# A change to a kernel

A Trainium2 kernel in raw Bass. Each change is traced through the code before it is run; then its result is given, and at the end why.

## The inputs

From the reference program:

~~~python
D_MODEL = 1024
BATCH = 1
SEQ = 256
DEPTH = 1
GLA_HEADS = 4
GLA_DK = 128
GLA_DV = 256
GLA_RANK = 16
GLA_TAU = 16.0
GLA_CHUNK = 64
MOBA_HEADS = 8
MOBA_DH = 64
MOBA_BLOCK = 256
MOBA_TOPK = 3
MOBA_Q_CHUNK = 16
REL_BUCKETS = 32
REL_MAX_DIST = 128
D_FF = 2816
CONV_W = 3
EPS = 1e-6
N_BRANCHES = 2
NEG_INF = -1e30
GLA_QK_W = GLA_HEADS * GLA_DK
GLA_V_W = GLA_HEADS * GLA_DV
MOBA_W = MOBA_HEADS * MOBA_DH
IN_SPLITS = (GLA_QK_W, GLA_QK_W, GLA_V_W, GLA_V_W, GLA_RANK, MOBA_W, MOBA_W, MOBA_W, N_BRANCHES * D_MODEL)
D_IN = 2 * GLA_QK_W + 2 * GLA_V_W + GLA_RANK + 3 * MOBA_W + N_BRANCHES * D_MODEL
D_MIX = D_MODEL
SB_HEADS = 8
SB_HEAD_DIM = 64
SB_WIDTH = SB_HEADS * SB_HEAD_DIM
POOL_WINDOWS = (2, 4, 8, 16)
POOL_GROUPS = len(POOL_WINDOWS)
POOL_WIDTH = D_MIX - SB_WIDTH
POOL_GROUP_DIM = POOL_WIDTH // POOL_GROUPS
IN_PROJ_COLS = 3 * SB_WIDTH + POOL_WIDTH
Q_BLOCK = 128
N_MEM = 256
MEM_HEADS = 4
MEM_HEAD_DIM = D_MODEL // MEM_HEADS
N_EXPERTS = 32
TOP_K = 4
def setup_inputs(seed=0):
    out = dict(first_inputs(seed))
    for name, value in second_inputs(seed + 1).items():
        if name != "x":
            out[name + "_2"] = value
    for name, value in third_inputs(seed + 2).items():
        if name != "x":
            out[name + "_3"] = value
    return out
def setup_inputs(seed=0):
    import zlib
    import numpy as np
    out = dict(_drawn_inputs(seed))
    spreads = {}
    factors = {'g_mem_q_2': 3.033,
     'b_expert_in_2': 5.637,
     'b_expert_out_2': 5.234,
     'l0_ffn1_norm_3': 3.948,
     'l0_a_q_norm_3': 8.0,
     'l0_a_k_norm_3': 8.0,
     'l0_idx_k_norm_3': 4.017,
     'l0_b_q_norm_3': 6.838,
     'l0_b_k_norm_3': 7.09,
     'l0_b_lq1_3': 3.402,
     'l0_b_lk1_3': 4.471,
     'l0_b_subln_3': 5.632,
     'l0_mem_norm_3': 8.0,
     'l0_mem_src_norm_3': 8.0,
     'l0_mem_q_norm_3': 8.0,
     'l0_mem_k_norm_3': 8.0,
     'l0_ffn2_norm_3': 7.668,
     'l1_ffn1_norm_3': 8.0,
     'l1_mix_norm_3': 8.0,
     'l1_c_q_norm_3': 8.0,
     'l1_c_k_norm_3': 8.0,
     'l1_c_rel_bias_3': 2.872,
     'l1_mem_norm_3': 8.0,
     'l1_mem_src_norm_3': 8.0,
     'l1_mem_q_norm_3': 8.0,
     'l1_mem_k_norm_3': 8.0,
     'l1_ffn2_norm_3': 28.255}
    for name, (base, spread) in spreads.items():
        noise = np.random.default_rng([zlib.crc32(name.encode()), seed]).standard_normal(out[name].shape)
        drawn = base * np.exp(spread * noise) if base else spread * noise
        out[name] = jnp.asarray(drawn.astype(out[name].dtype))
    for name, factor in factors.items():
        out[name] = (out[name] * factor).astype(out[name].dtype)
    return out
~~~

## The kernel

This version passes the check below. Parts that the changes do not touch are left out, as marked.

~~~python
import math
from contextlib import ExitStack
import numpy as np
import concourse.bass as bass
from concourse import mybir
F32 = mybir.dt.float32
ALU = mybir.AluOpType
ACT = mybir.ActivationFunctionType
AX_X = mybir.AxisListType.X
P = 128
T = 256
D = 1024
KT = D // P
CH = 4096
SLOTS = 5
PRE_SLOTS = 3
NEG = -1e30
FF = 2816
FT = FF // P
E = 32
LOT = 64
# ... lines 22 to 28 left out
    at, out = 0, {}
# ... lines 30 to 173 left out
        self.filled, self.emptied = filled, emptied
        self.fills, self.of = [0] * 8, {}
    def begin(self, pe, key, bank):
        n = self.fills[bank]
        if n:
            pe.wait_ge(self.emptied[bank], n)
        self.fills[bank] += 1
        self.of[key] = (bank, n)
        return bank
    def skip(self, bank, times):
        self.fills[bank] += times
    def wait_filled(self, eng, key):
        bank, n = self.of[key]
        eng.wait_ge(self.filled[bank], n + 1)
        return bank
    def wait_emptied(self, eng, key):
        bank, n = self.of[key]
        eng.wait_ge(self.emptied[bank], n + 1)
def build(nc, stream, small_d, const_d, onehot_d, x_d, mem2_d, mem3_d, b_down_d, tables_d, out_d):
    n_chunks = stream.shape[0]
    with ExitStack() as ctx:
        def sb(name, cols, parts=P):
            return ctx.enter_context(nc.sbuf_tensor(f"sb_{name}", [parts, cols], F32))
        WEIGHTS = sb("weights", SLOTS * CH + 2 * 1024 + KT * T)
        W = [WEIGHTS[:, s * CH:(s + 1) * CH] for s in range(SLOTS)]
        EX, TR, O = (WEIGHTS[:, SLOTS * CH + a:SLOTS * CH + b] for a, b in ((0, 1024), (1024, 2048), (2048, 4096)))
        X, H, SQ = sb("x", KT * T), sb("h", KT * T), sb("squares", KT * T)
        Q, K, R = sb("q", KT * T), sb("k", KT * T), sb("r", KT * T)
        V = sb("v", 3072)
        A = sb("a", 8192)
        RSTD, RSTD_X, BOTH_GAINS = sb("rstd", T + 2), sb("rstd_x", T), sb("both_gains", 18)
        ST, SM, REV = sb("stats", 64), sb("softmax_stats", 32), sb("reversal", P)
        NUMS = ctx.enter_context(nc.sbuf_tensor("sb_numbers", [P, 1 + 2 * MORE_LOTS], mybir.dt.int32))
        small, const = sb("small", N_SMALL), sb("const", N_CONST)
        PS = [ctx.enter_context(nc.psum_tensor(f"ps{b}", [P, 512], F32)) for b in range(8)]
        sems = {}
        def sem(name):
            if name not in sems:
                sems[name] = ctx.enter_context(nc.semaphore(name))
            return sems[name]
        banks = Banks([sem(f"bank{b}_filled") for b in range(8)], [sem(f"bank{b}_emptied") for b in range(8)])
        loaded = [sem(f"slot{s}_loaded") for s in range(SLOTS)]
        released = sem("chunks_released")
        def S(name, a=0, b=None):
            lo, hi = SMALL[name]
            return small[:, lo + a:hi if b is None else lo + b]
# ... lines 220 to 222 left out
        def tile(buf, i, n=1):
            return buf[:, i * T:(i + n) * T]
# ... lines 225 to 228 left out
        FACTOR, TOKEN_FACTOR = RSTD[:, 0:T], [RSTD[:, T + t:T + t + 1] for t in range(2)]
# ... lines 230 to 250 left out
        def norm_done(eng, name):
            norm_part(eng, name, norm_parts(name) - 1)
# ... lines 253 to 265 left out
        norm(dict(name="n_gla", src=O, n=8, group=2, mat=ones, inv=1 / 256, eps=eps6, gain=gain_of("gla_out"), dst=O))
# ... lines 267 to 271 left out
        norm(dict(name="n_sb", src=O, n=4, group=4, mat=ones, inv=1 / 512, eps=eps5, gain=gain_of("g_sb"), dst=O))
        norm(dict(name="n_pool", src=O[:, 4 * T:], n=4, group=4, mat=ones, inv=1 / 512, eps=eps5,
                  gain=gain_of("g_pool"), dst=O[:, 4 * T:]))
# ... lines 275 to 292 left out
        norm(dict(name="l0_nik", src=R[:, 4 * T:], n=1, group=1, mat=block64, inv=1 / 64, eps=eps6,
                  gain=lambda i: S("idx_k"), dst=R[:, 4 * T:]))
        norm(dict(name="l0_nsub", src=O[:, 4 * T:], n=4, group=1, mat=ones, inv=1 / 128, eps=eps6,
                  gain=gain_of("b_subln", False), dst=O[:, 4 * T:]))
# ... lines 297 to 331 left out
        GLA = dict(EP=A[:, 4096:5120], EN=A[:, 5120:6144], KE=A[:, 6144:7168], KTOK=A[:, 7168:8192],
# ... lines 333 to 343 left out
        SCALED = Q[:, 0:1024]
        STICK = T + P
        def stick(h, kind):
            at = (4 * (h % 2) + kind) * 512
# ... lines 348 to 355 left out
        PAIR = 2 * LOT
# ... lines 357 to 371 left out
        class Lots:
# ... lines 373 to 375 left out
            def sem(self, name):
                return sem(f"{self.tag}_{name}")
            def fill(self, i, bank, k):
                return i * PAIR_FILLS[bank] + (self.base[bank] + k)
            def wait_filled(self, eng, i, fill):
                eng.wait_ge(self.filled[fill[0]], self.fill(i, *fill) + 1)
            def wait_emptied(self, eng, i, fill):
                eng.wait_ge(self.emptied[fill[0]], self.fill(i, *fill) + 1)
# ... lines 384 to 394 left out
        COMBINED = [(Q[:, 0:1024], Q[:, 1024:2048], K[:, 0:1024]), (K[:, 1024:2048], O[:, 0:1024], O[:, 1024:2048])]
        TOKEN_SUMS, KEPT = [V[:, i * 512:(i + 1) * 512] for i in range(4)], [V[:, (8 + i) * T:(9 + i) * T] for i in range(4)]
# ... lines 397 to 400 left out
        BY_FEATURE = {"ka": (K, None), "qb": (Q[:, 4 * T:], 0.125), "kb": (K[:, 4 * T:], None), "ra": (R, None),
                      "u2": (R, None), "k2": (R[:, 4 * T:], None)}
        for l in ("l0", "l1"):
            PROJECTED[l] = [(f"{l}_q", 1), (f"{l}_k", 0), (f"{l}_k", 1), (f"{l}_v", 0), (f"{l}_v", 1)]
            BY_TOKEN[f"{l}_v"] = lambda t: V[:, t * 1024:(t + 1) * 1024]
            BY_FEATURE[f"{l}_q"], BY_FEATURE[f"{l}_k"] = (Q, None), (K, None)
        four = [O[:, 0:1024], O[:, 1024:2048], V[:, 2048:3072], EX[:, :]]
        spare = [W[PRE_SLOTS][:, i * 1024:(i + 1) * 1024] for i in range(4)]
        FOUR_SPARE = {"b1": spare, "b2": spare, "l0": four, "l1": four}
        SUMS_AT = {"b1": W[PRE_SLOTS + 1][:, 0:2048], "b2": W[PRE_SLOTS + 1][:, 0:2048], "l0": A[:, 6144:8192], "l1": R[:, 0:2048]}
        kept_early = [W[PRE_SLOTS + 1][:, 2048 + i * T:2048 + (i + 1) * T] for i in range(4)]
        kept_late = [TR[:, i * T:(i + 1) * T] for i in range(4)]
        PROJECT_KEPT = {"b1": kept_early, "b2": kept_early, "l0": kept_late, "l1": kept_late}
        BY_LOG = ("n_pool", "n_sb", "l0_nq", "l0_nk", "l1_nq", "l1_nk")
        SCALED_BEFORE, n_scaled = {}, 0
        for l in ("b1", "b2", "l0", "l1"):
# ... lines 417 to 420 left out
        def units_scaled(eng, name, n):
            eng.wait_ge(sem("units_scaled"), SCALED_BEFORE[name] + n)
# ... lines 423 to 428 stand in the diff
        DOWN_BANK = {1: 4, 5: 5, 2: 6, 6: 7, 4: 3, 3: 1, 7: 2}
        ACT_SUMS = [R[:, i * 1024:(i + 1) * 1024] for i in range(2)]
        PARTIAL = [V[:, 2048:2560], V[:, 2560:3072]]
        block = ctx.enter_context(nc.Block())
        @block.tensor
        def _(pe):
            chunk = [0]
            pending = [0]
            ring = [0]
# ... lines 438 to 464 left out
            def ring_bank(key):
                b = ring[0] % 4
                ring[0] += 1
                return banks.begin(pe, key, b)
            def fm(name, src, chunks, pairs=False, norm=None, between={}):
                for c in range(chunks):
                    w = next_chunk()
                    for u in range(2):
                        b = ring_bank((name, 2 * c + u))
                        for m in range(2):
                            col = m * 256 + u * P if pairs else (2 * u + m) * P
                            for k in range(KT):
                                if norm and c == u == m == 0 and k % 2 == 0:
                                    norm_part(pe, norm, k // 2)
                                if name == "qa" and c == u == m == 0 and k == 4:
                                    pe.wait_ge(loaded[0], 16)
                                ins = mm(PS[b][:, m * T:(m + 1) * T], w[:, k * 512 + col:k * 512 + col + P],
                                         src[k], k == 0, k == KT - 1)
                        ins.then_inc(banks.filled[b], 1)
                        if u:
                            end_chunk()
                        if 2 * c + u in between:
                            between[2 * c + u]()
# ... lines 488 to 517 left out
            def layer_memory_half(l, n):
                u, second = n // 2, n % 2
# ... lines 520 to 551 left out
            def down(name, src, before={}, between={}, ready=lambda k: None):
# ... lines 553 to 555 left out
                for c in range(-(-n // 4)):
# ... lines 557 to 564 left out
                    for k, m in order:
# ... lines 566 to 572 left out
                        if k in between and m == KT - 1:
                            between[k]()
                    end_chunk()
            def begin_norm(name):
                norm_number[name], squares_number[name] = norm_count[0], squares_count[0]
# ... lines 578 to 585 stand in the diff
                if name != "n_moe":
                    mm(PS[b][:, 0:T], ones, tile(SQ, 0), True, False, True)
                for t in range(2):
                    ins = mm(PS[b][:, T + t:T + t + 1], SQ[:, t * P:(t + 1) * P], ones[:, 0:1],
                             name == "n_moe" and t == 0, True, True)
                ins.then_inc(banks.filled[b], 1)
            def head_sums(name):
                begin_norm(name)
                b = ring_bank((name, 0))
                pe.wait_ge(sem("norm_squares"), squares_number[name] + 2)
                for i in range(4):
                    for t in range(2):
# ... lines 598 to 606 stand in the diff
                    ins = mm(PS[b][:, t * P:(t + 1) * P], ones, R[:, t * P:(t + 1) * P], True, True)
                ins.then_inc(banks.filled[b], 1)
            def sums(name):
# ... lines 610 to 612 left out
                for u in range(-(-groups // 2)):
                    b = ring_bank((name, u))
# ... lines 615 to 694 left out
            def values(name, a, h, probs, ready):
                b = banks.begin(pe, (name, "out", h), 7)
# ... lines 697 to 706 left out
            def seven_products(name, c):
                g = sevens[0]
                sevens[0] += 1
# ... lines 710 to 717 stand in the diff
                    return lambda k, m: w[:, (4 * k_half + k) * 512 + n_half * T + m * P:(4 * k_half + k) * 512 + n_half * T + m * P + P]
# ... lines 719 to 725 stand in the diff
                    for m in range(2):
                        for k in range(4):
# ... lines 728 to 733 stand in the diff
                    pe.wait_ge(sem("tokens_summed"), 4 * token_sets[0])
                pe.wait_ge(sem("combined"), 4 * n_combined + 4)
                product(fifth, combined(t1), summed(s1), begins=True).then_inc(sem("products"), 1)
                product(second, raw(1, 0), tokens(0, 1), begins=True, ends=True).then_inc(banks.filled[second], 1)
                pe.wait_ge(sem("kept"), 3 * g + 1)
                product(common, combined(t2), summed(s2)).then_inc(sem("products"), 1)
                product(fourth, combined(t4), tokens(1, 1), begins=True, ends=True).then_inc(banks.filled[fourth], 1)
                pe.wait_ge(sem("kept"), 3 * g + 2)
                product(fifth, raw(1, 1), summed(s4), ends=True).then_inc(banks.filled[fifth], 1)
                pe.wait_ge(sem("kept"), 3 * g + 3)
                product(common, raw(0, 1), summed(s3), ends=True).then_inc(banks.filled[common], 1)
                end_chunk()
            def project_seven(l, i, between=lambda: None):
# ... lines 747 to 751 left out
                seven_at[name, c], seven_number[name, c] = last_load[0], g
                n_combined = combined_number[name, c] = len(combined_number)
                t1, t2, t4 = project_buffers(l, i)
                s1, s2, s3, s4 = [SUMS_AT[l][:, j * 512:(j + 1) * 512] for j in range(4)]
                common, fifth, second, fourth = [banks.begin(pe, (name, role, c), 4 + j if i % 2 == 0 else 7 - j)
                                                 for j, role in enumerate(("common", "fifth", "second", "fourth"))]
                def raw(k_half, n_half):
                    at = lambda k: (4 * k_half + k) * 512 + n_half * T
# ... lines 760 to 762 left out
                def tokens(t_half, k_half):
                    at = lambda k: (4 * k_half + k) * T + t_half * P
# ... lines 765 to 777 left out
                product(common, raw(0, 0), tokens(0, 0), begins=True).then_inc(sem("products"), 1)
# ... lines 779 to 782 left out
                product(fifth, combined(t1), summed(s1), begins=True).then_inc(sem("products"), 1)
                product(second, raw(1, 0), tokens(0, 1), begins=True, ends=True).then_inc(banks.filled[second], 1)
                pe.wait_ge(sem("kept"), 3 * g + 1)
                product(common, combined(t2), summed(s2)).then_inc(sem("products"), 1)
                product(fourth, combined(t4), tokens(1, 1), begins=True, ends=True).then_inc(banks.filled[fourth], 1)
                pe.wait_ge(sem("kept"), 3 * g + 2)
                product(fifth, raw(1, 1), summed(s4), ends=True).then_inc(banks.filled[fifth], 1)
                between()
                pe.wait_ge(sem("kept"), 3 * g + 3)
                product(common, raw(0, 1), summed(s3), ends=True).then_inc(banks.filled[common], 1)
                end_chunk()
            def down_seven(name, ready):
                for c, tiles_ in enumerate(DOWN_TILES):
# ... lines 796 to 798 left out
                    half_n, first, last = len(tiles_) // 2, c == 0, c == len(DOWN_TILES) - 1
                    pe.wait_ge(sem(ready), tiles_[-1] + 1)
                    t1, t2, t4 = COMBINED[(c + 1) % 2]
                    s1, s2, s3, s4 = [ACT_SUMS[c % 2][:, i * T:(i + 1) * T] for i in range(4)]
                    def raw(k_half, n_half):
                        at = lambda k, m: (k_half * half_n + k) * D + n_half * 512 + m * P
# ... lines 805 to 807 left out
                    def tokens(t_half, k_half):
                        at = lambda k: (tiles_[0] + k_half * half_n + k) * T + t_half * P
# ... lines 810 to 1034 left out
            banks.wait_emptied(pe, ("vb", "common", 0))
# ... lines 1036 to 1038 left out
            pe.wait_ge(sem("gla_out"), 1)
            down("branch_a", tiles(O, 8))
            banks.wait_emptied(pe, ("moba", "out", 3))
# ... lines 1042 to 1050 stand in the diff
            first_sums("n_mix2")
            for i in range(3):
                project_seven("b2", i)
# ... lines 1054 to 1056 left out
            banks.wait_emptied(pe, ("v2", "common", 0))
            for i in range(8 + 2):
                if i < 8:
                    b = banks.begin(pe, ("sb_z", i), 4 + i % 2)
# ... lines 1061 to 1064 left out
                    if i == 0:
                        norm_done(pe, "n_memkv2")
# ... lines 1067 to 1089 left out
            down("w_out2", tiles(O[:, 4 * T:], 4) + tiles(O, 4),
                 ready=lambda k: k % 2 == 0 and norm_part(pe, "n_pool" if k < 4 else "n_sb", k % 4 // 2),
                 between={1: lambda: sums("n_sb")})
# ... lines 1093 to 1149 left out
                def begin(fill):
                    pe.wait_ge(L.emptied[fill[0]], L.fill(i, *fill))
                    return PS[fill[0]]
# ... lines 1153 to 1347 left out
        def _(act):
# ... lines 1349 to 1356 left out
            def copy(key, dst, src=lambda b: PS[b][:, :], func=ACT.Copy, scale=1.0):
                b = banks.wait_filled(act, key)
                act.activation(dst, src(b), func, scale=scale).then_inc(banks.emptied[b], 1)
# ... lines 1360 to 1405 left out
            def late_root(name):
                n = NORMS[name]
                b = banks.wait_filled(act, (name, 0))
                cols = slice(T if name == "n_moe" else 0, T if name == "n_memkv2" else T + 2)
                act.activation(n.get("factors", RSTD)[:, cols], PS[b][:, cols], ACT.Sqrt, bias=n["eps"],
                               scale=n["inv"]).then_inc(banks.emptied[b], 1)
# ... lines 1412 to 1478 left out
                def keep(i, b):
                    act.activation(KEPT[i], PS[b][:, 0:T], ACT.Copy).then_inc(sem("kept"), 1)
# ... lines 1481 to 1492 left out
                    act.wait_ge(sem("products"), 3 * g + 1)
# ... lines 1494 to 1496 left out
                    act.wait_ge(sem("products"), 3 * g + 2)
# ... lines 1498 to 1502 left out
                    act.wait_ge(sem("products"), 3 * g + 3)
# ... lines 1504 to 1509 left out
            def conv_silu(j):
                act.wait_ge(sem("conv_summed"), j + 1)
                act.activation(TR[:, (j % 2) * T:(j % 2 + 1) * T], EX[:, (j % 2) * 512:(j % 2) * 512 + T],
                               ACT.Silu).then_inc(sem("conv_silu"), 1)
            def memory(l, qn, before):
# ... lines 1515 to 1517 left out
                if l != "b2":
                    squares_only(f"{l}_nmq", x_ready(f"{name}_q"))
                    b = banks.wait_filled(act, (f"{l}_nmq", 0))
                    act.activation(RQ, PS[b][:, 0:8], ACT.Sqrt, bias=NORMS[f"{l}_nmq"]["eps"],
                                   scale=1.0).then_inc(banks.emptied[b], 1)
                softmax(name)
            def project_kept(l, i, meanwhile=lambda: None):
# ... lines 1525 to 1527 left out
                kept = PROJECT_KEPT[l]
                def keep(j, b, ins_sem):
                    if name in BY_TOKEN:
                        ins = act.activation(kept[j], PS[b][:, 0:T], ACT.Identity, scale=TOKEN_FACTOR[(0, 1, 0, 1)[j]])
                    else:
                        ins = act.activation(kept[j], PS[b][:, 0:T], ACT.Copy)
                    ins.then_inc(ins_sem, 1)
# ... lines 1535 to 1537 left out
                common, _ = banks.of[name, "common", c]
                fifth, _ = banks.of[name, "fifth", c]
                act.wait_ge(sem("products"), 3 * g + 1)
                last_read("second")
                keep(0, common, sem("kept"))
                act.wait_ge(sem("products"), 3 * g + 2)
                last_read("common")
                keep(1, fifth, sem("kept"))
                meanwhile()
                act.wait_ge(sem("products"), 3 * g + 3)
                last_read("fifth")
                keep(2, common, sem("kept"))
                fourth = banks.wait_filled(act, (name, "fourth", c))
# ... lines 1551 to 1563 left out
            for t in range(2):
                b = banks.wait_filled(act, ("z", t))
                t1 = GLA["T1"][:, t * 512:(t + 1) * 512]
                link(act.activation(t1, PS[b][:, :], ACT.Abs))
                link(act.activation(t1, t1, ACT.Exp, scale=-1.0))
                act.activation(t1, t1, ACT.Ln, bias=1.0).then_inc(sem("gla_softplus"), 1)
# ... lines 1570 to 1572 left out
            for u in range(2):
                b = banks.wait_filled(act, ("cum", u))
                act.activation(GLA["EP"][:, u * 512:(u + 1) * 512], PS[b][:, :], ACT.Exp, scale=1 / 16).then_inc(sem("gla_exp"), 1)
                act.activation(GLA["EN"][:, u * 512:(u + 1) * 512], PS[b][:, :], ACT.Exp, scale=-1 / 16).then_inc(banks.emptied[b], 1)
# ... lines 1577 to 1601 left out
                in_place("ra", R, u, ACT.Silu)
            softmax_pairs("moba")
            for u in range(8):
# ... lines 1605 to 1627 stand in the diff
            late_root("n_mix2")
            first_root("n_mix2")
            token_factors("n_mix2")
            for i in range(3):
                project_kept("b2", i)
            act.add_instruction(mybir.InstLoadActFuncSet(act_func_set_id=6, name=nc.get_next_instruction_name(),
                                                         engine=mybir.EngineType.Activation, ins=[], outs=[]))
            for i in range(8 + 1):
                if i < 8:
                    b = banks.wait_filled(act, ("sb_z", i))
                    t1 = stick(i, 0)
                    if i >= 2:
                        act.wait_ge(sem("sb_w"), i - 1)
                    link(act.activation(t1, PS[b][:, 0:STICK], ACT.Abs))
                    link(act.activation(t1, t1, ACT.Exp, scale=-1.0))
                    act.activation(t1, t1, ACT.Ln, bias=1.0).then_inc(sem("sb_softplus"), 1)
                    if i < 4:
                        copy(("mem2_k", i), tile(K, 2 * i, 2))
# ... lines 1646 to 1667 left out
            for t in range(2):
                act.wait_ge(sem("router_max"), t + 1)
                act.activation(GATE_EXP[:, t * E:(t + 1) * E], LOGIT[:, t * 36:t * 36 + E], ACT.Exp,
                               bias=ST[:, 20 + t:21 + t]).then_inc(sem("router_exp"), 1)
# ... lines 1672 to 1675 left out
            def pair(i, L):
                def copy_of(fill, dst, cols=512):
                    L.wait_filled(act, i, fill)
                    act.activation(dst, PS[fill[0]][:, 0:cols], ACT.Copy).then_inc(L.emptied[fill[0]], 1)
# ... lines 1680 to 1761 left out
        def _(dve):
# ... lines 1763 to 1793 left out
            def late_norm(name, x_part, meanwhile=lambda: None):
                n = NORMS[name]
                def add_squares(part):
                    dve.wait_ge(sem("norm_squares"), squares_number[name] + part + 1)
                    if part:
                        if "first" in n:
                            dve.tensor_tensor(tile(R, 0, 2), tile(R, 0, 2), tile(R, 2 * part, 2), ALU.add)
                        link(dve.tensor_tensor(tile(SQ, 0, 2), tile(SQ, 0, 2), tile(SQ, 2 * part, 2), ALU.add))
                for part in range(4):
                    x_part(part)
                    for i in (2 * part, 2 * part + 1):
                        ins = dve.tensor_scalar(tile(n["dst"], i), tile(n["src"], i), n["gain"](i), None, ALU.mult)
                    ins.then_inc(sem("norm_results"), 1)
                    if part:
                        add_squares(part - 1)
                add_squares(3)
                if "first" in n:
                    dve.tensor_tensor(tile(R, 0), tile(R, 0), tile(R, 1), ALU.add)
                    link(dve.tensor_tensor(tile(SQ, 0), tile(SQ, 0), tile(SQ, 1), ALU.add))
                    dve.scalar_tensor_tensor(out=tile(SQ, 0), in0=tile(R, 0), scalar=n["first"]["then"], in1=tile(SQ, 0),
                                             op0=ALU.mult, op1=ALU.add).then_inc(sem("squares_summed"), 1)
                else:
                    dve.tensor_tensor(tile(SQ, 0), tile(SQ, 0), tile(SQ, 1), ALU.add).then_inc(sem("squares_summed"), 1)
                meanwhile()
                banks.wait_emptied(dve, (name, 0))
                cols = slice(T if name == "n_moe" else 0, T + 2)
                dve.reciprocal(RSTD[:, cols], RSTD[:, cols]).then_inc(sem("factors"), 1)
                dve.wait_ge(sem("factors"), LATE[name] + 1)
            def source_sum(name):
                for part in range(4):
                    dve.wait_ge(sem("norm_squares"), squares_number[name] + part + 1)
                    if part:
                        link(dve.tensor_tensor(tile(SQ, 0, 2), tile(SQ, 0, 2), tile(SQ, 2 * part, 2), ALU.add))
                dve.tensor_tensor(tile(SQ, 0), tile(SQ, 0), tile(SQ, 1), ALU.add).then_inc(sem("squares_summed"), 1)
# ... lines 1828 to 1831 left out
            def source_norm(name, part):
                n = NORMS[name]
                for i in (2 * part, 2 * part + 1):
                    ins = dve.scalar_tensor_tensor(out=tile(n["dst"], i), in0=tile(n["src"], i), scalar=n["gain"](i),
                                                   in1=RSTD_X[:, :], op0=ALU.mult, op1=ALU.mult)
                ins.then_inc(sem("norm_results"), 1)
# ... lines 1838 to 1845 left out
            def x_added_part(name, scale=1.0):
                def part(i):
                    add_part(name, i, scale)
                    banks.wait_emptied(dve, (name, i))
                return part
            def scale_pair(key, dst, scale=None, row=FACTOR):
                b = banks.wait_filled(dve, key)
                halves = lambda ap: ap.rearrange("p (m t) -> p m t", m=2)
                factor = row.unsqueeze(1).broadcast_to([P, 2, T])
                if scale:
                    ins = dve.scalar_tensor_tensor(out=halves(dst), in0=halves(PS[b][:, :]), scalar=scale, in1=factor,
                                                   op0=ALU.mult, op1=ALU.mult)
                else:
                    ins = dve.tensor_tensor(halves(dst), halves(PS[b][:, :]), factor, ALU.mult)
                ins.then_inc(banks.emptied[b], 1)
# ... lines 1861 to 1903 left out
                    fill(p)
            def maxima(b, slot, causal):
# ... lines 1906 to 1913 stand in the diff
                                      (s3, part(0, 0), part(1, 0), ALU.subtract), (s4, part(0, 1), s2, ALU.subtract)):
                    token_steps[0] += 1
                    dve.tensor_tensor(dst, a, b, op).then_inc(done, 1)
                    dve.wait_ge(done, token_steps[0])
            def combine(name, c):
# ... lines 1919 to 1925 stand in the diff
                dve.tensor_tensor(t1, part(0, 1), part(0, 0), ALU.subtract).then_inc(done, 1)
                dve.tensor_tensor(part(0, 1), part(1, 1), part(0, 1), ALU.subtract).then_inc(done, 1)
                dve.wait_ge(done, 4 * g + 1)
                dve.tensor_tensor(t2, part(1, 1), t1, ALU.subtract).then_inc(done, 1)
                dve.wait_ge(done, 4 * g + 3)
                dve.tensor_tensor(t4, part(1, 0), t2, ALU.subtract).then_inc(done, 1)
            def project_combine(l, i):
# ... lines 1933 to 1935 left out
                quarter = lambda k, n: W[slot][:, :].rearrange("p (k n) -> p k n", n=512)[:, 4 * k:4 * k + 4, n * T:(n + 1) * T]
                t1, t2, t4 = [t.rearrange("p (k n) -> p k n", n=T) for t in project_buffers(l, i)]
                done, g, n = sem("combined"), seven_number[name, c], combined_number[name, c]
                dve.tensor_tensor(t1, quarter(0, 1), quarter(0, 0), ALU.subtract).then_inc(done, 1)
                dve.tensor_tensor(quarter(0, 1), quarter(1, 1), quarter(0, 1), ALU.subtract).then_inc(done, 1)
                dve.wait_ge(done, 4 * n + 1)
                if i:
                    dve.wait_ge(sem("products"), 3 * g - 1)
                dve.tensor_tensor(t2, quarter(1, 1), t1, ALU.subtract).then_inc(done, 1)
                dve.wait_ge(done, 4 * n + 3)
                if i:
                    dve.wait_ge(sem("products"), 3 * g)
                dve.tensor_tensor(t4, quarter(1, 0), t2, ALU.subtract).then_inc(done, 1)
            def project_out(l, i):
                name, c = PROJECTED[l][i]
                by_token, kept_at = name in BY_TOKEN, PROJECT_KEPT[l]
                buf, scale = (None, None) if by_token else BY_FEATURE[name]
                g = seven_number[name, c]
                by_tile = lambda ap: ap.rearrange("p (m t) -> p m t", m=2)
                def out(role, kept, t, n):
                    b, _ = banks.of[name, role, c]
                    if by_token:
                        at = c * 512 + n * T
# ... lines 1959 to 1962 left out
                b = banks.wait_filled(dve, (name, "second", c))
                dve.wait_ge(sem("kept"), 3 * g + 1)
                out("second", 0, 0, 0).then_inc(banks.emptied[b], 1)
                b = banks.wait_filled(dve, (name, "fifth", c))
                dve.wait_ge(sem("kept"), 3 * g + 3)
                out("fifth", 2, 0, 1).then_inc(banks.emptied[b], 1)
                b = banks.wait_filled(dve, (name, "common", c))
                banks.wait_emptied(dve, (name, "fourth", c))
                out("common", 3, 1, 0)
                out("common", 1, 1, 1).then_inc(banks.emptied[b], 1)
                banks.wait_emptied(dve, (name, "common", c))
# ... lines 1974 to 1982 left out
            def down_sums(name, c, acts):
                tiles_ = DOWN_TILES[c]
                half_n = len(tiles_) // 2
                slot, nth = seven_at[name, c]
                dve.wait_ge(loaded[slot], 16 * (nth + 1))
                weights = W[slot][:, 0:len(tiles_) * D].rearrange("p (k n) -> p k n", n=D)
                t1, t2, t4 = [t[:, 0:half_n * 512].rearrange("p (k n) -> p k n", n=512) for t in COMBINED[(c + 1) % 2]]
                combine_parts(lambda k, n: weights[:, k * half_n:(k + 1) * half_n, n * 512:(n + 1) * 512], t1, t2, t4,
                              combined_number[name, c])
                dve.wait_ge(sem(acts), tiles_[-1] + 1)
                tokens = A[:, tiles_[0] * T:(tiles_[-1] + 1) * T].rearrange("p (k t) -> p k t", t=T)
                part = lambda t, k: tokens[:, k * half_n:(k + 1) * half_n, t * P:(t + 1) * P]
                s1, s2, s3, s4 = [ACT_SUMS[c % 2][:, i * T:i * T + half_n * P].rearrange("p (k t) -> p k t", t=P) for i in range(4)]
                done = sem("acts_summed")
                for dst, a, b, op in ((s1, part(1, 0), part(1, 1), ALU.add), (s2, s1, part(0, 0), ALU.subtract),
                                      (s3, part(0, 0), part(1, 0), ALU.subtract), (s4, part(0, 1), s2, ALU.subtract)):
                    act_steps[0] += 1
                    dve.tensor_tensor(dst, a, b, op).then_inc(done, 1)
                    dve.wait_ge(done, act_steps[0])
# ... lines 2002 to 2015 left out
                def add(x, term):
                    return dve.scalar_tensor_tensor(out=x, in0=term, scalar=scale, in1=x, op0=ALU.mult, op1=ALU.add)
# ... lines 2018 to 2052 left out
                def add(key, kept, dst, t):
                    b, _ = banks.of[key]
                    return dve.tensor_tensor(by_tile(dst)[:, :, t * P:(t + 1) * P], by_tile(PS[b][:, 0:T]), by_tile(kept), ALU.add)
# ... lines 2056 to 2065 left out
                    dve.wait_ge(sem("kept"), 3 * g + 1)
                    add((name, "second", c), KEPT[0], gates, 0).then_inc(banks.emptied[b], 1)
                    b = banks.wait_filled(dve, (name, "fifth", c))
                    dve.wait_ge(sem("kept"), 3 * g + 3)
# ... lines 2070 to 2117 left out
            for t in range(2):
                b, _ = banks.of[("z", t)]
# ... lines 2120 to 2141 left out
            at = GLA["AT"].rearrange("p (n i) -> p n i", i=P)
# ... lines 2143 to 2165 left out
            for i in range(4, 7):
                project_combine("b1", i + 1)
                project_out("b1", i)
            norm_out("n_gla")
            project_out("b1", 7)
            dve.wait_ge(sem("ra_act"), 4)
            norm_done(dve, "n_gla")
# ... lines 2173 to 2175 left out
            for name, g in (("branch_a", 0), ("branch_b", 1)):
                for i in range(4):
# ... lines 2178 to 2180 left out
                    dve.tensor_tensor(gate, gate, PS[b][:, :], ALU.mult).then_inc(banks.emptied[b], 1)
                    if g:
                        banks.wait_emptied(dve, ("branch_a", i))
# ... lines 2184 to 2229 stand in the diff
            src = R[:, 0:4 * T]
            g4 = lambda ap: ap.rearrange("p (g t) -> p g t", t=T)
            bufs = [POOLED, POOL_B]
            for i in range(4):
                sh = 1 << i
                dst = bufs[i % 2]
                s4, d4 = g4(src), g4(dst)
                dve.tensor_copy(d4[:, :, 0:sh], s4[:, :, 0:sh])
                if i:
                    dve.tensor_copy(d4[:, 0:i, sh:], s4[:, 0:i, sh:])
                link(dve.tensor_tensor(d4[:, i:4, sh:], s4[:, i:4, sh:], s4[:, i:4, 0:T - sh], ALU.add))
# ... lines 2241 to 2248 left out
            for i in range(8 + 2):
                if i < 8:
# ... lines 2251 to 2254 left out
                    t1, ls = stick(i, 0), stick(i, 1)
# ... lines 2256 to 2258 left out
                    dve.tensor_tensor(t1, PS[b][:, 0:STICK], sp, ALU.subtract).then_inc(banks.emptied[b], 1)
# ... lines 2260 to 2668 left out
~~~

## The check

Each version is built for the chip and then run in the instruction-level simulator with its race detector on. The run must end, and the outputs must be finite and agree with the reference within bounds. A version can fail by a data race, a semaphore race, a deadlock, NaN or inf, wrong values, a read of memory that it has not written, or a refusal by the build. The simulator fills memory that was never written with NaN and refuses most reads of bytes that still belong to an earlier tile. The race detector takes semaphore waits and drains, with what follows from them, as order. Queue order serves between TensorE's matmuls and transposes, except in the row-tile case below; on another engine it does not order a compute instruction's write after an earlier compute instruction's read, whatever the distance. It also counts as data races, when nothing orders them, two engines on one PSUM bank and 32-partition quadrant, reads included; two matmuls from different row tiles of one tiling mode into one bank and quadrant; and two Pool instructions in which different Q7 cores both read or both write the same 16 partitions, the cores being counted from each operand's start partition. A wait on an engine's compute instruction covers its earlier compute instructions. Most reads of SBUF or PSUM bytes last written under another tensor's name are refused, padding included.

## Change 1, to the kernel above

~~~diff
--- before.py
+++ after.py
@@ -423,6 +423,13 @@
         def project_buffers(l, i):
             return [FOUR_SPARE[l][(3 * i + j) % 4] for j in range(3)]
         BY_SEVEN = FT // 2
+        SEVEN_BUFFERS, SEVEN_SUMS, SEVEN_KEPT, SEVEN_TOKENS = {}, {}, {}, {}
+        for l, n in (("l0", 1), ("l0", 2), ("l1", 1), ("l1", 2)):
+            name = f"{l}_ffn{n}"
+            SEVEN_BUFFERS[name], SEVEN_SUMS[name], SEVEN_KEPT[name], SEVEN_TOKENS[name] = COMBINED, TOKEN_SUMS, KEPT, H
+        SEVEN_BUFFERS["conv"] = [(spare[0], spare[1], spare[2]), (spare[3], W[PRE_SLOTS + 1][:, 3072:4096], K[:, 0:1024])]
+        SEVEN_SUMS["conv"] = [W[PRE_SLOTS + 1][:, i * 512:(i + 1) * 512] for i in range(4)]
+        SEVEN_KEPT["conv"], SEVEN_TOKENS["conv"] = kept_early, V[:, 0:2048]
         seven_at, seven_number, combined_number = {}, {}, {}
         DOWN_TILES = [range(4 * c, 4 * c + 4) for c in range(4)] + [range(16, 18), range(18, 22)]
         DOWNS = ["w_down", "l0_ffn1_down", "l0_ffn2_down", "l1_ffn1_down", "l1_ffn2_down"]
@@ -578,8 +585,8 @@
                 squares_count[0] += norm_parts(name)
                 if NORMS[name]["dst"] is not None:
                     norm_count[0] += norm_parts(name)
-            def late_sums(name):
-                b = ring_bank((name, 0))
+            def late_sums(name, bank=None):
+                b = ring_bank((name, 0)) if bank is None else banks.begin(pe, (name, 0), bank)
                 pe.wait_ge(sem("squares_summed"), LATE[name] + 1)
                 if name == "n_mix":
                     pe.wait_ge(sem("const_loaded"), 16)
@@ -598,9 +605,9 @@
                         ins = mm(PS[b][:, 2 * i + t:2 * i + t + 1], SQ[:, i * T + t * P:i * T + (t + 1) * P],
                                  ones[:, 0:1], True, True, True)
                 ins.then_inc(banks.filled[b], 1)
-            def source_sums(name):
+            def source_sums(name, bank=None):
                 begin_norm(name)
-                late_sums(name)
+                late_sums(name, bank)
             def first_sums(name):
                 b = ring_bank((NORMS[name]["first"]["name"], 0))
                 for t in range(2):
@@ -710,8 +717,9 @@
                 w = next_chunk()
                 seven_at[name, c], seven_number[name, c] = last_load[0], g
                 n_combined = combined_number[name, c] = len(combined_number)
-                t1, t2, t4 = COMBINED[c % 2]
-                s1, s2, s3, s4 = TOKEN_SUMS
+                t1, t2, t4 = SEVEN_BUFFERS[name][c % 2]
+                s1, s2, s3, s4 = SEVEN_SUMS[name]
+                source = SEVEN_TOKENS[name]
                 common, second, fifth, fourth = [banks.begin(pe, (name, part, c), 4 * (c % 2) + i)
                                                  for i, part in enumerate(("common", "second", "fifth", "fourth"))]
                 def raw(k_half, n_half):
@@ -719,7 +727,7 @@
                 def combined(t):
                     return lambda k, m: t[:, k * T + m * P:k * T + m * P + P]
                 def tokens(t_half, k_half):
-                    return lambda k: H[:, (4 * k_half + k) * T + t_half * P:(4 * k_half + k) * T + t_half * P + P]
+                    return lambda k: source[:, (4 * k_half + k) * T + t_half * P:(4 * k_half + k) * T + t_half * P + P]
                 def summed(s):
                     return lambda k: s[:, k * P:(k + 1) * P]
                 def product(b, weights, moving, begins=False, ends=False):
@@ -728,6 +736,8 @@
                             ins = mm(PS[b][:, m * P:(m + 1) * P], weights(k, m), moving(k), begins and m == k == 0,
                                      ends and k == 3, True)
                     return ins
+                if (name, c) == ("conv", 1):
+                    pe.wait_ge(sem("tokens_scaled"), 1)
                 product(common, raw(0, 0), tokens(0, 0), begins=True).then_inc(sem("products"), 1)
                 if c == 1:
                     token_sets[0] += 1
@@ -1042,9 +1052,11 @@
             down("branch_b", tiles(Q, 4))
             down("w_out", tiles(GATES, 8), ready=lambda k: pe.wait_ge(sem("mixed"), k // 2 + 1))
             begin_norm("n_ffn")
-            fm("conv", h, FT // 2, pairs=True, norm="n_ffn",
-               between={0: lambda: late_sums("n_ffn"), 6: lambda: source_sums("n_memkv2"),
-                        12: lambda: source_sums("n_mem3")})
+            fm("conv", h, 1, pairs=True, norm="n_ffn", between={0: lambda: late_sums("n_ffn")})
+            for c in range(1, BY_SEVEN):
+                seven_products("conv", c)
+                if c in (3, 7):
+                    source_sums({3: "n_memkv2", 7: "n_mem3"}[c], 7)
             down_seven("w_down", "conv_act")
             begin_norm("n_mix2")
             fm("q2", h, 1, norm="n_mix2", between={0: lambda: late_sums("n_mix2")})
@@ -1605,23 +1617,43 @@
                 in_place("gates", GATES, u, ACT.Sigmoid)
             squares_only("n_ffn", x_ready("w_out"))
             late_root("n_ffn")
-            for j in range(FT):
-                if j in (3, 9):
-                    name = {3: "n_memkv2", 9: "n_mem3"}[j]
+            def conv_own(c):
+                for j in (2 * c, 2 * c + 1):
+                    if c:
+                        banks.wait_emptied(act, ("conv", "common", c))
+                        act.wait_ge(sem("conv_act"), j - 1)
+                    else:
+                        banks.wait_emptied(act, ("conv", j))
+                    for m in range(2):
+                        at, ch = (j % 2) * 512 + m * T, m * FT + j
+                        act.activation(EX[:, at:at + T], SCALED[:, at:at + T], ACT.Identity, bias=S("conv_b", ch, ch + 1),
+                                       scale=S("conv_w2", ch, ch + 1)).then_inc(sem("conv_own"), 1)
+            kept = SEVEN_KEPT["conv"]
+            for c in range(1, BY_SEVEN):
+                g = seven_number["conv", c]
+                common, _ = banks.of["conv", "common", c]
+                fifth, _ = banks.of["conv", "fifth", c]
+                def keep(i, b):
+                    act.activation(kept[i], PS[b][:, 0:T], ACT.Copy).then_inc(sem("kept"), 1)
+                act.wait_ge(sem("products"), 3 * g + 1)
+                if c > 1:
+                    banks.wait_emptied(act, ("conv", "second", c - 1))
+                keep(0, common)
+                conv_own(c - 1)
+                act.wait_ge(sem("products"), 3 * g + 2)
+                keep(1, fifth)
+                if c in (4, 8):
+                    late_root({4: "n_memkv2", 8: "n_mem3"}[c])
+                act.wait_ge(sem("products"), 3 * g + 3)
+                keep(2, common)
+                copy(("conv", "fourth", c), kept[3], lambda b: PS[b][:, 0:T])
+                conv_silu(2 * c - 2)
+                conv_silu(2 * c - 1)
+                if c in (2, 6):
+                    name = {2: "n_memkv2", 6: "n_mem3"}[c]
                     squares_only(name, lambda eng, part: eng.wait_ge(sem(f"{name}_loaded"), 16))
-                if j in (7, 13):
-                    late_root({7: "n_memkv2", 13: "n_mem3"}[j])
-                banks.wait_emptied(act, ("conv", j))
-                if j >= 2:
-                    act.wait_ge(sem("conv_act"), j - 1)
-                for m in range(2):
-                    c = m * FT + j
-                    act.activation(EX[:, (j % 2) * 512 + m * T:(j % 2) * 512 + (m + 1) * T],
-                                   SCALED[:, (j % 2) * 512 + m * T:(j % 2) * 512 + (m + 1) * T],
-                                   ACT.Identity, bias=S("conv_b", c, c + 1), scale=S("conv_w2", c, c + 1)
-                                   ).then_inc(sem("conv_own"), 1)
-                if j >= 1:
-                    conv_silu(j - 1)
+            conv_own(BY_SEVEN - 1)
+            conv_silu(FT - 2)
             conv_silu(FT - 1)
             copy(("w_down", 1), PARTIAL[0])
             squares_only("n_mix2", x_ready("w_down"))
@@ -1906,8 +1938,8 @@
                 for t in range(2):
                     ins = dve.tensor_reduce(stat("max", slot)[:, t:t + 1], PS[b][:, keys(causal, t)], AX_X, ALU.max)
                 link(ins)
-            def sum_tokens(sums_=TOKEN_SUMS):
-                part = lambda t, k: H[:, :].rearrange("p (k t) -> p k t", t=T)[:, 4 * k:4 * k + 4, t * P:(t + 1) * P]
+            def sum_tokens(sums_=TOKEN_SUMS, source=H):
+                part = lambda t, k: source[:, :].rearrange("p (k t) -> p k t", t=T)[:, 4 * k:4 * k + 4, t * P:(t + 1) * P]
                 s1, s2, s3, s4 = [s.rearrange("p (k t) -> p k t", t=P) for s in sums_]
                 done = sem("tokens_summed")
                 for dst, a, b, op in ((s1, part(1, 0), part(1, 1), ALU.add), (s2, s1, part(0, 0), ALU.subtract),
@@ -1919,7 +1951,7 @@
                 slot, nth = seven_at[name, c]
                 dve.wait_ge(loaded[slot], 16 * (nth + 1))
                 part = lambda k, n: W[slot][:, :].rearrange("p (k n) -> p k n", n=512)[:, 4 * k:4 * k + 4, n * T:(n + 1) * T]
-                t1, t2, t4 = [t.rearrange("p (k n) -> p k n", n=T) for t in COMBINED[c % 2]]
+                t1, t2, t4 = [t.rearrange("p (k n) -> p k n", n=T) for t in SEVEN_BUFFERS[name][c % 2]]
                 combine_parts(part, t1, t2, t4, combined_number[name, c])
             def combine_parts(part, t1, t2, t4, g):
                 done = sem("combined")
@@ -2184,46 +2216,81 @@
                         banks.wait_emptied(dve, ("branch_b", i))
                         dve.tensor_tensor(tile(GATES, 2 * i, 2), tile(GATES, 2 * i, 2), gate, ALU.add
                                           ).then_inc(sem("mixed"), 1)
-            def convolve(j):
+            def taps(j):
                 dve.wait_ge(sem("conv_own"), 2 * j + 2)
                 e = EX[:, (j % 2) * 512:(j % 2) * 512 + 512]
                 u = SCALED[:, (j % 2) * 512:(j % 2) * 512 + 512]
-                for k, s in ((1, 1), (0, 2)):
+                for k, sh in ((1, 1), (0, 2)):
                     for m in range(2):
                         c = m * FT + j
-                        last = dve.scalar_tensor_tensor(out=e[:, m * T + s:(m + 1) * T], in0=u[:, m * T:(m + 1) * T - s],
-                                                        scalar=S(f"conv_w{k}", c, c + 1), in1=e[:, m * T + s:(m + 1) * T],
+                        last = dve.scalar_tensor_tensor(out=e[:, m * T + sh:(m + 1) * T], in0=u[:, m * T:(m + 1) * T - sh],
+                                                        scalar=S(f"conv_w{k}", c, c + 1), in1=e[:, m * T + sh:(m + 1) * T],
                                                         op0=ALU.mult, op1=ALU.add)
                         if m == 1 and k == 1:
                             link(last)
                 last.then_inc(sem("conv_summed"), 1)
+            def gated(j):
+                dve.wait_ge(sem("conv_summed"), j + 1)
                 dve.wait_ge(sem("conv_silu"), j + 1)
+                e = EX[:, (j % 2) * 512:(j % 2) * 512 + 512]
                 dve.tensor_tensor(tile(A, j), TR[:, (j % 2) * T:(j % 2 + 1) * T], e[:, T:2 * T], ALU.mult
                                   ).then_inc(sem("conv_act"), 1)
-            late_norm("n_ffn", x_added_part("w_out"))
-            for j in range(FT + 1):
-                if j < FT:
-                    if j >= 2:
-                        dve.wait_ge(sem("conv_act"), j - 1)
-                    scale_pair(("conv", j), SCALED[:, (j % 2) * 512:(j % 2) * 512 + 512])
-                if j in (5, 11):
-                    source_sum({5: "n_memkv2", 11: "n_mem3"}[j])
-                if j == 8:
+            def conv_results(c):
+                if c == 0:
+                    for j in range(2):
+                        scale_pair(("conv", j), SCALED[:, j * 512:(j + 1) * 512])
+                    return
+                g, kept = seven_number["conv", c], SEVEN_KEPT["conv"]
+                units = SCALED.rearrange("p (j m t) -> p j m t", j=2, m=2)
+                by_tile = lambda ap: ap.rearrange("p (m t) -> p m t", m=2)
+                def add(part, i, m, t):
+                    b, _ = banks.of["conv", part, c]
+                    return dve.tensor_tensor(units[:, :, m, t * P:(t + 1) * P], by_tile(PS[b][:, 0:T]), by_tile(kept[i]), ALU.add)
+                b = banks.wait_filled(dve, ("conv", "second", c))
+                dve.wait_ge(sem("kept"), 3 * g + 1)
+                add("second", 0, 0, 0).then_inc(banks.emptied[b], 1)
+                b = banks.wait_filled(dve, ("conv", "fifth", c))
+                dve.wait_ge(sem("kept"), 3 * g + 3)
+                add("fifth", 2, 1, 0).then_inc(banks.emptied[b], 1)
+                b = banks.wait_filled(dve, ("conv", "common", c))
+                banks.wait_emptied(dve, ("conv", "fourth", c))
+                add("common", 3, 0, 1)
+                add("common", 1, 1, 1).then_inc(banks.emptied[b], 1)
+            def first_conv():
+                norm_done(dve, "n_ffn")
+                combine("conv", 1)
+            late_norm("n_ffn", x_added_part("w_out"), first_conv)
+            for i in range(4):
+                ins = dve.tensor_tensor(V[:, i * 512:(i + 1) * 512].rearrange("p (m t) -> p m t", m=2),
+                                        tile(H, 2 * i, 2).rearrange("p (m t) -> p m t", m=2),
+                                        FACTOR.unsqueeze(1).broadcast_to([P, 2, T]), ALU.mult)
+            ins.then_inc(sem("tokens_scaled"), 1)
+            dve.wait_ge(sem("tokens_scaled"), 1)
+            sum_tokens(SEVEN_SUMS["conv"], V[:, 0:2048])
+            for c in range(BY_SEVEN):
+                conv_results(c)
+                if c + 2 < BY_SEVEN:
+                    combine("conv", c + 2)
+                elif c + 2 == BY_SEVEN:
+                    down_sums("w_down", 0, "conv_act")
+                taps(2 * c)
+                taps(2 * c + 1)
+                gated(2 * c)
+                gated(2 * c + 1)
+                if c in (2, 6):
+                    source_sum({2: "n_memkv2", 6: "n_mem3"}[c])
+                if c == 4:
                     source_factors("n_memkv2", RSTD_X[:, :])
-                if 9 <= j <= 12:
-                    source_norm("n_memkv2", j - 9)
-                if j == 14:
+                if 5 <= c <= 8:
+                    source_norm("n_memkv2", c - 5)
+                if c == 8:
                     source_factors("n_mem3", RSTD_M)
-                if j == FT - 5:
-                    down_sums("w_down", 0, "conv_act")
-                if j:
-                    convolve(j - 1)
             down_rest("w_down", "conv_act")
             late_norm("n_mix2", seven_added("w_down"), lambda: first_projected("b2", "n_mix2"))
             scale_units("q2", Q, range(2), 0.125)
             project_combine("b2", 1)
+            project_out("b2", 0)
             first_norm("n_mix2")
-            project_out("b2", 0)
             project_combine("b2", 2)
             project_out("b2", 1)
             units_scaled(dve, "u2", 2)
~~~

### Trace

1. The diff, in order.
- Tables: "conv" gets buffers spare[0..3] (W[3]), W[4] columns 3072:4096 and K[:,0:1024]; sums in W[4] 0:2048; kept in W[4] 2048:3072; tokens in V[:,0:2048].
- `late_sums`/`source_sums`: optional bank.
- `seven_products`: looks up buffers, sums and token source by name; conv 1 waits `tokens_scaled`.
- PE main: `fm` for conv chunk 0, seven products for chunks 1..10, source sums in bank 7 after 3 and 7.
- ACT: `conv_own`, keeps, the fourth copy, silu, with squares and roots moved.
- `sum_tokens`, `combine`: parametrised.
- DVE: `taps`, `gated`, `conv_results`, V scaling, new loop; `project_out("b2", 0)` moved ahead of `first_norm`.

2. Buffer overlap. W[4] splits into 0:2048, 2048:3072 and 3072:4096, which are disjoint. W[3] gives four 1024 quarters; even chunks take 0..2, odd chunks take quarter 3, W[4]'s last quarter and K[:,0:1024]. `project_buffers`, `SUMS_AT` and `PROJECT_KEPT` keep b1 and b2 scratch in these slots, before and after conv, so weights likely do not rotate there between. K's last printed readers precede w_out, and DVE has consumed w_out before `first_conv`. SCALED is Q[:,0:1024], disjoint. Where mem2 and mem3 are loaded is left out.

3. Does chunk 1 read V or the sums too early? DVE scales H by FACTOR into V after `late_norm`, which ends with `dve.wait_ge(sem("factors"), LATE[name] + 1)`. The last of four writes increments `tokens_scaled`; DVE waits for 1 before `sum_tokens`, and a wait on an engine's compute instruction covers its earlier compute instructions. PE waits for 1 at ("conv", 1), and then `tokens_summed` at 4*token_sets. Conv is the first printed set in the new order, and both sides count in program order. H is ready because `first_conv` calls `norm_done`.

4. Layout. `fm` with pairs uses column m*256 + u*P. In seven products `raw` uses n_half*T + m*P, so n_half is the gate/up half and m the unit. `units` is viewed p j m t, and `add(part, i, m, t)` writes both units of half m and token half t. The pairings second/0/(0,0), fifth/2/(1,0), common/3/(0,1), common/1/(1,1) equal those in `project_out`, `out(role, kept, t, n)`, once its argument order is swapped. Inputs are already scaled through V; chunk 0 still gets FACTOR by `scale_pair`. The values agree.

5. PSUM banks. Chunk 1 uses 4..7, chunk 2 uses 0..3, chunk 10 uses 0..3. Each `begin` waits for the earlier fill's emptying. Common, second and fifth are emptied by DVE, fourth by ACT's `copy`. `keep(0, common)` runs between products 3g+1 and PE's wait for kept 3g+1, so PE does not write common then. Fifth is guarded by 3g+2, and the second read of common by 3g+3. The Trainium skill's PSUM page makes any two engines in one bank and quadrant a collision; these waits separate them. Bank 7: after chunk 3, `source_sums` begins once the fourth has been copied; `late_root` at ACT c=4 empties it before chunk 5's fourth begins.

6. Kept buffers. At c=2 `keep(0)` overwrites kept[0]; does DVE still read it? `wait_emptied("second", 1)` closes that. `keep(1)` follows `conv_own(1)`, which waits common 1 emptied, DVE's last add, covering kept 1, 2 and 3.

7. EX, SCALED and TR for c=5, units 10 and 11. `conv_own(5)` waits common 5 emptied, so SCALED is written, and `conv_act` ≥ 9 then 10, so `gated(8)` and `gated(9)` have read EX and TR. `gated` waited for `conv_silu`, which orders ACT's own earlier EX reads. DVE's next SCALED write, in `conv_results(6)`, follows `taps(11)`, which waited `conv_own` ≥ 24, and `gated(11)`, which waited `conv_summed` ≥ 12. DVE's own read-before-write is thus closed by a semaphore. Trip 0 waits on the two `scale_pair` results; the last, `conv_own(10)`, stands after the ACT loop with `conv_silu` 20 and 21.

8. Combined buffers. `combine("conv", 4)` at DVE trip 2 rewrites chunk 2's t buffers. `conv_results(2)` has waited second, fifth and common filled and fourth emptied, so every product of chunk 2 has ended. `combine(1)` occurs in `late_norm`, `combine(2)` at trip 0, `combine(10)` at trip 8, `down_sums` at trip 9: the same order as PE's numbering. `down_sums` uses K[:,1024:] and O, away from conv scratch. The later write of K[:,0:1024] in `down_rest` follows chunk 9's fourth.

9. Deadlock, middle trip c=5. PE chunk 5 needs `combine(5)` from DVE trip 3. ACT keeps common, then `conv_own(4)` needs `conv_results(4)` and `gated(6)`, `gated(7)` from DVE trip 3. Those need `conv_silu(7)`, at the end of ACT trip 4. DVE trip 4 asks for weights of chunk 6, whose slot with three slots was chunk 3's, already finished. `taps(8)` then gets `conv_own(4)`. There is no cycle.

10. Memory norms. ACT writes squares at the end of c=2; DVE sums at trip 2 after `gated(5)`, whose silu is in ACT trip 3. PE waits after chunk 3, which needs neither that sum nor a later trip. ACT's `late_root` at c=4 and DVE's `source_factors` at trip 4 follow. Squares for n_mem3 at c=6 come after that root, so SQ has been read. At 6, 7, 8 the pattern repeats. `source_norm` runs at 5..8, after the factors.

11. End of conv. DVE trip 10 needs only chunk 10 and ACT's tail; PE's w_down products wait `conv_act`. `gated(21)` raises it to 22.

12. Does `project_out("b2", 0)` before `first_norm` break order? It waits on kept and banks. PE runs `first_sums` before `project_seven("b2", 0)`, and ACT runs `first_root` before `project_kept`. So nothing printed in its chain needs `first_norm`. If its output lands in R, `first_sums` precedes that chunk's products on PE. The bodies of `first_norm` and `token_factors` are left out and remain a small risk.

13. Operands. `seven_products` keeps 128-column fp32 outputs in one bank; DVE's adds take one PSUM and one SBUF input; ACT copies PSUM to SBUF. All are legal.

14. The forecast is a pass. The riskiest new access is PE reading V[:,0:2048] across chunks 1 to 10, closed by `tokens_scaled`; the remaining doubt is in left-out lines about the memory loads and `first_norm`.

Verdict before the run: it passes the check (chance of passing: 73 in 100).

### Result

The version passed the check.

## Why change 1 passed

A near version deadlocked:

~~~text
DeadlockException: Deadlock detected!
simulate(): machine quiescent with 48 timeline(s) still parked — deadlock:
  core 0 I-10788: parked on SemWait { wait: SyncWait { sync_type: semaphore, id: 144, ant_name: Some("products"), wait_mode: sem_ge_imm, wait_value: Some(34), wait_reg: None }, receive_overhead_ns: 4 }
  core 0 I-13244: parked on SemWait { wait: SyncWait { sync_type: semaphore, id: 201, ant_name: Some("conv_own"), wait_mode: sem_ge_imm, wait_value: Some(14), wait_reg: None }, receive_overhead_ns: 7 }
[cut]
~~~

From that version to this one:

~~~diff
--- before.py
+++ after.py
@@ -586,6 +586,6 @@
                 if NORMS[name]["dst"] is not None:
                     norm_count[0] += norm_parts(name)
-            def late_sums(name):
-                b = ring_bank((name, 0))
+            def late_sums(name, bank=None):
+                b = ring_bank((name, 0)) if bank is None else banks.begin(pe, (name, 0), bank)
                 pe.wait_ge(sem("squares_summed"), LATE[name] + 1)
                 if name == "n_mix":
@@ -606,7 +606,7 @@
                                  ones[:, 0:1], True, True, True)
                 ins.then_inc(banks.filled[b], 1)
-            def source_sums(name):
+            def source_sums(name, bank=None):
                 begin_norm(name)
-                late_sums(name)
+                late_sums(name, bank)
             def first_sums(name):
                 b = ring_bank((NORMS[name]["first"]["name"], 0))
@@ -1057,6 +1057,5 @@
                 seven_products("conv", c)
                 if c in (3, 7):
-                    ring[0] += (3 - ring[0]) % 4
-                    source_sums({3: "n_memkv2", 7: "n_mem3"}[c])
+                    source_sums({3: "n_memkv2", 7: "n_mem3"}[c], 7)
             down_seven("w_down", "conv_act")
             begin_norm("n_mix2")
@@ -1644,4 +1643,6 @@
                 act.wait_ge(sem("products"), 3 * g + 2)
                 keep(1, fifth)
+                if c in (4, 8):
+                    late_root({4: "n_memkv2", 8: "n_mem3"}[c])
                 act.wait_ge(sem("products"), 3 * g + 3)
                 keep(2, common)
@@ -1652,6 +1653,4 @@
                     name = {2: "n_memkv2", 6: "n_mem3"}[c]
                     squares_only(name, lambda eng, part: eng.wait_ge(sem(f"{name}_loaded"), 16))
-                if c in (4, 8):
-                    late_root({4: "n_memkv2", 8: "n_mem3"}[c])
             conv_own(BY_SEVEN - 1)
             conv_silu(FT - 2)
~~~

The easiest place to break is the bank given to the memory norms' sums. `seven_products` calls `banks.begin` on all four of its banks before its first product, so any fill left unemptied in one of them stops the whole chunk. After chunk 3 the call is `source_sums({3: "n_memkv2", 7: "n_mem3"}[c], 7)`. Chunk 4 takes banks 0 to 3, so bank 7 is next wanted by chunk 5's fourth, and `late_root` empties it during ACT's c = 4.

The near version's `ring[0] += (3 - ring[0]) % 4` sent the sums to bank 3, which is chunk 4's fourth. PE then waited for `late_root` before any product of chunk 4, while `late_root` stood at the end of ACT's c = 4, behind `act.wait_ge(sem("products"), 3 * g + 1)`.

The message fits. `products` 34 is 3·11 + 1, and with eight b1 products first, g = 11 is conv chunk 4. `conv_own` 14 is `taps(6)`, which needs `conv_own(3)`, issued in ACT's c = 4 after that wait. PE's parked wait is cut, so its bank is read from the code.

Moving `late_root` ahead of 3g + 3 alone would still leave it behind 3g + 1 (not run). The rule comes from the code: `begin` waits for the bank's earlier fills to be emptied.

The trace in hindsight. The forecast was right. Step 5 decided it: it put the sums in bank 7, after chunk 3's fourth, and had `late_root` at c = 4 empty it before chunk 5's fourth. Step 9 ran chunk 5 rather than chunk 4, the trip where the near version stuck, and step 14 named V as the riskiest access instead of this bank. Steps 2 and 12 rested partly on left-out lines (the memory loads, `first_norm`, `token_factors`); the simulator pass settles both doubts for the checker, not for the chip.

To carry over. When a reduction is slotted between products that begin several PSUM banks up front, check which product next begins its bank, and that the engine emptying the bank does so before any wait on that product.
